# A change to a kernel

A Trainium2 kernel in raw Bass. Each change is traced through the code before it is run; then its result is given, and at the end why.

## The inputs

From the reference program:

~~~python
D_MODEL = 1024
BATCH = 1
SEQ = 256
DEPTH = 2
CHUNK = 64
N_A_LAYERS = DEPTH // 2
N_B_LAYERS = DEPTH - N_A_LAYERS
MIX_WIDTH = D_MODEL
MEM_TOKENS = 256
MEM_HEADS = 4
MEM_WIDTH = D_MODEL // 4
MEM_HEAD_DIM = MEM_WIDTH // MEM_HEADS
A_WIDTH = MIX_WIDTH - MEM_WIDTH
A_HEADS = 4
A_HEAD_DIM = A_WIDTH // A_HEADS
A_CONV = 4
B_HEAD_DIM = 64
B_HEADS = A_WIDTH // B_HEAD_DIM
B_WIDTH = B_HEADS * B_HEAD_DIM
BAND_CHUNKS = 9
BAND = BAND_CHUNKS * CHUNK
KV_PAD = BAND - CHUNK
MAX_REL = 128
REL_SIZE = MAX_REL + CHUNK
D_FF = ((8 * D_MODEL // 3 + 127) // 128) * 128
FFN_CONV = 3
A_IN = 4 * A_WIDTH + 2 * A_HEADS + MEM_WIDTH
B_IN = B_WIDTH + MEM_WIDTH
EPS = 1e-6
D_FF_2 = 2816
N_NORMS = 6
HEAD_DIM = 64
CONV_CH = 512
CONV_K = 31
SWA_HQ = 8
SWA_HKV = 2
SWA_G = SWA_HQ // SWA_HKV
WINDOW = 128
BLK = 128
FOX_H = 16
AB_IN = 2 * CONV_CH + SWA_HQ * HEAD_DIM + 2 * SWA_HKV * HEAD_DIM
AB_OUT = CONV_CH + SWA_HQ * HEAD_DIM
FOX_IN = 3 * FOX_H * HEAD_DIM + FOX_H
NEG = -1e30
def setup_inputs(seed=0):
    out = dict(first_inputs(seed))
    for name, value in second_inputs(seed + 1).items():
        if name != "x":
            out[name + "_2"] = value
    return out
def setup_inputs(seed=0):
    import zlib
    import numpy as np
    out = dict(_drawn_inputs(seed))
    spreads = {}
    factors = {'a_conv_b': 5.126, 'ffn_conv_b': 3.146, 'conv_ln_b_2': 3.628}
    for name, (base, spread) in spreads.items():
        noise = np.random.default_rng([zlib.crc32(name.encode()), seed]).standard_normal(out[name].shape)
        drawn = base * np.exp(spread * noise) if base else spread * noise
        out[name] = __import__('jax').numpy.asarray(drawn.astype(out[name].dtype))
    for name, factor in factors.items():
        out[name] = (out[name] * factor).astype(out[name].dtype)
    return out
~~~

## The kernel

This version passes the check below. Parts that the changes do not touch are left out, as marked.

~~~python
from contextlib import ExitStack
import concourse.bass as bass
from concourse import mybir
F32 = mybir.dt.float32
F32R = mybir.dt.float32r
BF16 = mybir.dt.bfloat16
ALU = mybir.AluOpType
ACT = mybir.ActivationFunctionType
AXX = mybir.AxisListType.X
P = 128
D = 1024
NCH = D // P
SEQ = 256
NTB = SEQ // P
HALF = 512
RING = 10
SLOTE = 1056
# ... lines 18 to 23 left out
A_WIDTH = 768
A_HEADS = 4
A_DH = A_WIDTH // A_HEADS
ACH = A_WIDTH // P
VA = A_DH + 1
DH = 64
B_HEADS = 12
REL = 192
CHUNK = 64
MEM_HEADS = 4
# ... lines 34 to 41 left out
CAUSAL = 3 * P
GATES = 2 * A_HEADS
# ... lines 44 to 53 stand in the diff
    GROUPS[("ffn", f)] = (FFN_AT[f], 4, 512)
def gate_slots(f, s):
    return FFN_AT[f] + 4 + 6 * (s - 1)
def down_slots(f, s):
# ... lines 58 to 74 stand in the diff
POST = 4
FINAL = EV[1]
FREED = {}
def count_releases():
    n = 0
    for name in ORDER:
# ... lines 81 to 85 left out
        if name[0] == "ffn":
            for s in range(1, STEPS):
                for part in range(2):
                    t = gate_slots(name[1], s) + 2 * part
# ... lines 90 to 100 stand in the diff
            [down_slots(name, s) + k for s in range(STEPS) for k in range(2)]
        for t in slots[:-1]:
# ... lines 103 to 112 left out
C_MIX, C_FFN, C_KV, C_FINAL, C_ACW, C_ACB, C_AHG = 0, 16, 32, 40, 48, 96, 108
C_NG2, C_LNG, C_LNB = 128, 224, 228
# ... lines 115 to 123 stand in the diff
    while left:
        n = min(left, P - at % P)
        out.append((at // P, at % P, n))
        at, left = at + n, left - n
    return out
# ... lines 129 to 139 stand in the diff
    return [(0, 256), (256, 512)] if kind.startswith("mem") else [(0, P), (P, CAUSAL)]
def build(nc, x, mem, norm_mix_g, norm_ffn_g, a_w_in, a_gate_b, a_conv_w, a_conv_b, a_head_g, a_w_out,
          kv_norm_g, w_kv, b_w_in, b_rel_bias, b_w_out, mem_w_kv, ffn_w_up, ffn_conv_w, ffn_conv_b,
# ... lines 143 to 146 left out
    with ctx:
# ... lines 148 to 152 left out
        with nc.sbuf_tensor("raw", [P, RING, SLOTE], F32) as raw:
# ... lines 154 to 156 left out
        act_parts = sb("act_parts", [P, 2, NCH, SEQ], F32R)
        with nc.sbuf_tensor("tk", [P, NTB, HALF], F32) as tk:
            pass
        hid_even = sb("hid_even", [P, 2, 2, SEQ], F32R)
        hid_odd = sb("hid_odd", [P, 2, 2, SEQ], F32R)
        rstd = sb("rstd", [P, SEQ])
        with nc.sbuf_tensor("post_g", [P, D], F32) as post_g:
            pass
        mem_out = sb("mem_out", [P, 2, MCH, SEQ], F32R)
        qk = sb("qk", [P, 16, SEQ])
# ... lines 167 to 173 left out
        ident = sb("ident", [P, P])
        mean_c = sb("mean_c", [P, P])
        turn8 = sb("turn8", [P, P])
# ... lines 177 to 196 left out
        rx = sb("rx", [P, NTB])
# ... lines 198 to 200 left out
        with nc.sbuf_tensor("rowf", [FOX_H, 2, CAUSAL], F32R) as rowf:
            pass
        misc = sb("misc", [P, 4 * CAUSAL])
        with nc.sbuf_tensor("aux", [P, B_HEADS * CAUSAL], F32) as aux:
# ... lines 205 to 214 left out
        relb = aux[:, :].rearrange("p (h k) -> p h k", h=B_HEADS)
# ... lines 216 to 226 left out
        qm = qk[:, 14:16, :]
        sqv = tk[:, :, :].rearrange("p b (c t) -> p (b c) t", c=2)
        rstd_c = qk[:, 5, :]
        def diag(j):
            if j < 16:
                return qk[:, 8 + j // 2, j % 2 * P:(j % 2 + 1) * P]
            if j < 30:
                at = (j - 16) // 7 * D + P + (j - 16) % 7 * P
# ... lines 235 to 245 left out
        def act_part(part, c, b):
            return act_parts[:, part, c, b * P:(b + 1) * P]
# ... lines 248 to 251 left out
        rstd2 = rstd[:, :].rearrange("p (a t) -> p a t", a=1).to_broadcast([P, 2, SEQ])
        def hid_whole(s, part):
            return (hid_odd if s % 2 else hid_even)[:, part, :, :]
        def hid_part(s, b, part):
            return hid_whole(s, part)[:, :, b * P:(b + 1) * P]
# ... lines 257 to 263 stand in the diff
            return 4 * NARROW if t in NARROW_SLOTS else 2 * HALF
        two = [ctx.enter_context(nc.psum_tensor(f"two{j}", [P, 1024], F32)) for j in range(4)]
        bank = [two[j // 2][:, j % 2 * 512:(j % 2 + 1) * 512] for j in range(8)]
        acc = [[bank[0], bank[1]], [bank[2], bank[3]]]
# ... lines 268 to 272 left out
        place, before = {}, {}
        for phase, ways in WAYS.items():
# ... lines 275 to 278 left out
        landed = [sem(f"landed{r}") for r in range(RING)]
        hi_done = sem("hi_done")
        lo_done = sem("lo_done")
        w_tm = sem("w_tm")
        w_dn = sem("w_dn")
        pj_full = [sem(f"pj_full{b}") for b in range(NTB)]
        pj_free = [sem(f"pj_free{b}") for b in range(NTB)]
        t_full = [sem(f"t_full{b}") for b in range(NTB)]
        t_free = [sem(f"t_free{b}") for b in range(NTB)]
        acc_full = sem("acc_full")
        xt_full = sem("xt_full")
        ah = sem("ah")
        al = sem("al")
# ... lines 292 to 302 left out
        fp_full = sem("fp_full")
        fp_taken = sem("fp_taken")
        rstd_ps = sem("rstd_ps")
# ... lines 306 to 338 left out
        h_olo = sem("h_olo")
# ... lines 340 to 386 left out
        def cols(c0, c=0, n=1):
            return par[:, c0 + c:c0 + c + n]
        @block.sync
        def _(sp):
            def slot_free(t):
                if t < RING:
                    return
                kind, n = FREED[t - RING]
                sp.wait_ge({"tm": w_tm, "pj": pj_full[1], "gu": gu_full, "fp": fp_full, "dn": w_dn, "acc": acc_full}[kind], n)
            def by_rows(w):
                return w.rearrange("(k p) n -> p k n", p=P)
            def group(name, w, n0):
                a, ns, n = GROUPS[name]
                k, v = NCH // ns, by_rows(w)
                for i in range(ns):
                    slot_free(a + i)
                    sp.dma_start(raw[:, (a + i) % RING, 0:k * n].rearrange("p (k n) -> p k n", k=k),
                                 v[:, i * k:(i + 1) * k, n0:n0 + n]).then_inc(landed[(a + i) % RING], 16)
# ... lines 405 to 448 left out
            def load_relb():
                sp.wait_ge(acc_full, 4 * EV["a"] + 4)
                sp.wait_ge(tab_out, 16)
                sp.dma_start(relb[:, :, 0:P],
                             bass.AP(tensor=tab_dram.tensor, offset=P, ap=[[1, P], [512, B_HEADS], [1, P]])).then_inc(relb_in, 16)
# ... lines 454 to 463 stand in the diff
            for name, n0 in (("ABG", 512), ("ABU", 0), ("ABQ", 1024), ("ABK", 1536)):
                group(name, ab_w_in_2[0], n0)
            out_rows("swa", ab_w_out_2[0])
            def swap_keys():
                for b in range(NTB):
                    sp.wait_ge(t_free[b], TI["ABK"] + 1)
                sp.dma_start(kswap[0:64, :], qk[64:128, 4, :]).then_inc(kswap_in, 16)
                sp.dma_start(kswap[64:128, :], qk[0:64, 4, :]).then_inc(kswap_in, 16)
            swap_keys()
            ffn(3, ffn_w_gate_2[0, 1], 0, ffn_w_up_2[0, 1], 0, ffn_w_down_2[0, 1])
# ... lines 474 to 488 stand in the diff
                for half in range(2):
                    sp.wait_ge(x_upd, 4 * EV[5] + 2 * b + half + 1)
                    sp.dma_start(out[0, b * P:(b + 1) * P, half * HALF:(half + 1) * HALF],
                                 x_tok[:, b, half * HALF:(half + 1) * HALF]).then_inc(stored, 16)
            sp.wait_ge(stored, 16 * 4)
        @block.gpsimd
        def _(pool):
# ... lines 496 to 545 left out
            for h in range(A_HEADS):
                pool.wait_ge(ml_e, h + 1)
                ev = e_sb[:, h % 2, :].rearrange("p (a k) -> p a k", a=3)[:, 0:3:2, :]
                nc.gpsimd.affine_select(out=ev, in_=ev, compare_op=ALU.is_ge, fill=0.0, base=0,
# ... lines 550 to 563 stand in the diff
                    pool.wait_ge(h_max, PAIR0["swa"] + n - 1)
                for half in range(2):
                    slope = 2.0 ** (-8.0 * (2 * n + half + 1) / SWA_HQ)
                    nc.gpsimd.tensor_scalar(swab[:, n % 2, half * CAUSAL:(half + 1) * CAUSAL], dist[:, :],
                                            -slope * DH ** 0.5, None, ALU.mult).then_inc(swab_ready, 1)
# ... lines 569 to 587 left out
        def _(act):
            split = [0]
            def splits(upto):
                while split[0] <= min(upto, SLOTS - 1):
                    t = split[0]
                    act.wait_ge(landed[t % RING], LANDED[t])
                    n = slot_size(t)
                    nc.scalar.copy(w_hi[:, t % RING, 0:n], raw[:, t % RING, 0:n]).then_inc(hi_done, 1)
                    split[0] += 1
# ... lines 597 to 621 left out
            def normed_hi(key, b):
                idx, inst, ni, col = NORMS[key]
                for half in range(2):
                    act.wait_ge(xt_full, 4 * idx + 2 * b + half + 1)
                    for c in range(4 * half, 4 * half + 4):
                        nc.scalar.activation(act_part(0, c, b), acc[b][half][:, c % 4 * P:(c % 4 + 1) * P], ACT.Copy,
                                             scale=cols(col, c)).then_inc(ah, 1)
# ... lines 629 to 646 left out
            def rx_ready(key, b):
                act.wait_ge(rx_done, 2 * NORMS[key][2] + b + 1)
            def whole(name, b):
                act.wait_ge(pj_full[b], GI[name] + 1)
# ... lines 651 to 701 left out
            def to_tk(name, key, b, n=HALF, at=0):
                whole(name, b)
                rx_ready(key, b)
                return nc.scalar.activation(tk[:, b, 0:n], pj[b][:, at:at + n], ACT.Copy, scale=rx[:, b:b + 1])
            def to_values(b, at, lo, n):
                return nc.scalar.activation(vtok[:, b, at:at + n], pj[b][:, lo:lo + n], ACT.Copy, scale=rx[:, b:b + 1])
            def turned(name, dst, b, n):
                act.wait_ge(t_full[b], TI[name] + 1)
                nc.scalar.copy(dst, tb[b][:, 0:n * P].rearrange("p (k t) -> p k t", k=n)).then_inc(t_free[b], 1)
# ... lines 711 to 726 left out
            def pt_copy(phase, n):
                kind, _, _ = PAIRS[phase][n]
                g, w = PAIR0[phase] + n, width(kind)
                act.wait_ge(h_pt, g + 1)
                if g >= 2:
                    act.wait_ge(h_o, g - 1)
                nc.scalar.copy(pt_sb[:, g % 2, :].rearrange("p (a n) -> p a n", a=2)[:, :, 0:w],
                               place[g][:, :].rearrange("p (a n) -> p a n", a=2)[:, :, 0:w]).then_inc(h_ptc, 1)
            def o_hi(phase, n):
                g, (kind, _, c) = PAIR0[phase] + n, PAIRS[phase][n]
                act.wait_ge(h_o, g + 1)
                nc.scalar.copy(out_whole(kind, c, 0), place[g][:, 0:SEQ]).then_inc(h_ohi, 1)
# ... lines 739 to 816 left out
            exps("a_mem", 0)
# ... lines 818 to 824 left out
            exps("a_mem", 1)
# ... lines 826 to 873 left out
            for b in range(NTB):
                for c in range(ACH):
                    if c % 4 == 0:
                        act.wait_ge(ml_t, 2 * b + c // 4 + 1)
                    nc.scalar.activation(act_part(0, c, b), hm_turned(b, c), ACT.Copy, scale=cols(C_AHG, c)).then_inc(ml_yhi, 1)
            splits(45)
# ... lines 880 to 907 stand in the diff
            arrive(EV[1], 2, ACT.Silu)
            ffn(2, False)
# ... lines 910 to 975 left out
                exps("fox", 2 * m)
# ... lines 977 to 979 left out
                exps("fox", 2 * m + 1)
# ... lines 981 to 993 left out
        def _(dve):
            chain = [0]
            split = [0]
            def step(ins):
                chain[0] += 1
                ins.then_inc(dve_step, 1)
                dve.wait_ge(dve_step, chain[0])
            def splits(upto):
                while split[0] <= min(upto, SLOTS - 1):
                    t = split[0]
                    dve.wait_ge(hi_done, t + 1)
                    r, n = t % RING, slot_size(t)
                    nc.vector.tensor_tensor(w_lo[:, r, 0:n], raw[:, r, 0:n], w_hi[:, r, 0:n], ALU.subtract).then_inc(lo_done, 1)
                    split[0] += 1
# ... lines 1008 to 1010 left out
            def rx_ready(key, b):
                dve.wait_ge(rx_done, 2 * NORMS[key][2] + b + 1)
            def normed_lo(key, b):
                idx, inst, ni, col = NORMS[key]
                for half in range(2):
                    dve.wait_ge(ah, 16 * inst + 8 * b + 4 * half + 4)
                    for c in range(4 * half, 4 * half + 4):
                        nc.vector.scalar_tensor_tensor(out=act_part(1, c, b), in0=acc[b][half][:, c % 4 * P:(c % 4 + 1) * P],
                                                       scalar=cols(col, c), in1=act_part(0, c, b), op0=ALU.mult,
                                                       op1=ALU.subtract).then_inc(al, 1)
# ... lines 1021 to 1130 left out
            def turned(name, dst, b, at, n):
                dve.wait_ge(t_full[b], TI[name] + 1)
                return nc.vector.tensor_copy(dst[:, :, b * P:(b + 1) * P],
                                             tb[b][:, at * P:(at + n) * P].rearrange("p (k t) -> p k t", k=n))
# ... lines 1135 to 1181 left out
            def o_lo(phase, n):
                g, (kind, _, c) = PAIR0[phase] + n, PAIRS[phase][n]
                dve.wait_ge(h_ohi, g + 1)
                nc.vector.tensor_tensor(out_whole(kind, c, 1), place[g][:, 0:SEQ], out_whole(kind, c, 0), ALU.subtract).then_inc(h_olo, 1)
# ... lines 1186 to 1348 left out
            for b in range(NTB):
                for c in range(ACH):
                    if c % 4 == 0:
                        dve.wait_ge(ml_yhi, ACH * b + min(c + 4, ACH))
                    nc.vector.scalar_tensor_tensor(out=act_part(1, c, b), in0=hm_turned(b, c), scalar=cols(C_AHG, c),
                                                   in1=act_part(0, c, b), op0=ALU.mult, op1=ALU.subtract).then_inc(ml_ylo, 1)
            splits(45)
# ... lines 1356 to 1378 stand in the diff
            arrive(EV[1], 2)
            ffn(2, False)
            arrive(EV[2], "swa")
            def take_u(b):
                dve.wait_ge(pj_full[b], GI["ABU"] + 1)
# ... lines 1384 to 1387 left out
            def tap(c, j):
                src = apad[:, c, j:j + SEQ]
# ... lines 1390 to 1446 left out
            def f_sums():
                dve.wait_ge(gates_c, 2)
                nc.vector.tensor_scalar(c_sb[:, :, :], st[:, 64:64 + NTB * FOX_H].rearrange("p (b h) -> p b h", b=2), DH ** 0.5,
                                        None, ALU.mult).then_inc(gates_a, 1)
            def f_rows():
                dve.wait_ge(gates_t, 2)
                nc.vector.tensor_copy(pick[:, :], ident[0:FOX_H, 0:FOX_H])
                step(nc.vector.tensor_scalar(rowc[:, :], st[0:FOX_H, SEQ:2 * SEQ], -1.0, None, ALU.mult))
                nc.vector.tensor_copy(rowf[:, 0, 0:P], rowc[:, 0:P])
# ... lines 1456 to 1465 stand in the diff
            take_fvb(0)
            splits(430)
# ... lines 1468 to 1470 left out
            sigmoid_end(2, FOX_H, 0)
            splits(432)
# ... lines 1473 to 1481 stand in the diff
                    o_lo("fox", 2 * m - 2)
                splits(t + 6)
                scores("fox", 2 * m)
                if m:
# ... lines 1486 to 1499 stand in the diff
            arrive(EV["fox"], 5)
            ffn(5, False)
# ... lines 1502 to 1504 left out
        def _(pe):
            def mm(dst, a, w, start, stop):
                return nc.tensor.matmul(dst, a, w, start=start, stop=stop, skip_group_check=True)
            def slot_ready(t):
                pe.wait_ge(lo_done, t + 1)
            def whole_slot(t, k):
                n = slot_size(t) // k
                return [w[:, t % RING, 0:k * n].rearrange("p (k n) -> p k n", k=k) for w in (w_hi, w_lo)]
            def project(name, b):
# ... lines 1514 to 1517 left out
                for k in range(NCH):
# ... lines 1519 to 1521 left out
                    hi, lo = whole_slot(t, per)
# ... lines 1523 to 1549 left out
            def turn(name, b, n, src=None):
                pe.wait_ge(pj_free[b], GI[name] + 1)
                if TI[name]:
                    pe.wait_ge(t_free[b], TI[name])
                src = tk[:, b, :] if src is None else src
                for c in range(n):
                    ins = nc.tensor.transpose(tb[b][:, c * P:(c + 1) * P], src[:, c * P:(c + 1) * P], ident[:, :])
                ins.then_inc(t_full[b], 1)
            def turn_x(key, b):
                idx = NORMS[key][0]
                for half in range(2):
# ... lines 1561 to 1565 left out
                        pe.wait_ge(x_upd, 4 * (idx - 2) + 2 * b + half + 1)
                    for c in range(4):
# ... lines 1568 to 1579 stand in the diff
                def gate_or_up(s, part):
                    n, dst = later(f, s), gate_up(s, part)
                    if s >= 3:
                        pe.wait_ge(ff_hid if part else ff_raw, n - 2)
                    elif s == 2:
                        pe.wait_ge(t_free[part], TI[("ffn", f)] + 1)
                    else:
                        pe.wait_ge(pj_free[part], GI[("ffn", f)] + 1)
                    for i in range(2):
                        t = gate_slots(f, s) + 2 * part + i
                        slot_ready(t)
                        hi, lo = whole_slot(t, 4)
# ... lines 1592 to 1599 left out
                def down(s, b):
# ... lines 1601 to 1606 left out
                    for half in range(2):
                        for k in range(2):
                            t = down_slots(f, s) + k
                            slot_ready(t)
                            hi, lo = whole_slot(t, 2)
# ... lines 1612 to 1616 left out
                            if end:
                                ins.then_inc(acc_full, 1)
                            elif b and half:
                                ins.then_inc(w_dn, 1)
# ... lines 1621 to 1627 stand in the diff
                gate_or_up(1, 1)
                for s in range(1, LAST):
# ... lines 1630 to 1637 left out
            def out_chunk(phase, ready, i, b):
                first, order, _ = OUT[phase]
                c, t = order[i], first + i
# ... lines 1641 to 1647 stand in the diff
                    mm(acc[b][half], a_hi, hi[:, half, :], i == 0, False)
                    mm(acc[b][half], a_hi, lo[:, half, :], False, False)
                    ins = mm(acc[b][half], a_lo, hi[:, half, :], False, end)
                    if end:
                        ins.then_inc(acc_full, 1)
                if b and not end:
                    ins.then_inc(w_dn, 1)
            def project_out(phase, ready, between=None):
# ... lines 1656 to 1682 left out
            def scores(phase, n):
                kind, h0, _ = PAIRS[phase][n]
                g = PAIR0[phase] + n
                if before[g]:
                    pe.wait_ge(h_olo, before[g])
                for half in range(2):
                    h = h0 + half
                    q, k = head_qk(kind, h)
                    dst = place[g][:, half * 512:(half + 1) * 512]
                    if kind == "fox":
# ... lines 1693 to 1704 stand in the diff
                g = PAIR0[phase] + n
                pe.wait_ge(h_p, g + 1)
# ... lines 1707 to 1713 left out
            def values(phase, n):
# ... lines 1715 to 1717 left out
                for half in range(2):
                    dst = place[g][DH * half:DH * (half + 1), :]
                    pt = pt_sb[:, g % 2, half * 512:(half + 1) * 512]
                    nc.tensor.matmul(dst[:, 0:SEQ], head_v(kind, h0 + half, 0), pt[:, 0:SEQ], start=True, stop=False,
                                     skip_group_check=True)
# ... lines 1723 to 1726 left out
            def attention(phase, between=None):
# ... lines 1728 to 1742 left out
            def all_taken(name, last_turn):
                for b in range(NTB):
                    pe.wait_ge(pj_free[b], GI[name] + 1)
                    pe.wait_ge(t_free[b], TI[last_turn] + 1)
# ... lines 1747 to 1860 left out
            def a_ready(c, b):
                if c < ACH:
# ... lines 1863 to 1906 stand in the diff
                    ins = nc.tensor.matmul(bank[i][:, 0:SEQ], diag(j), apad[:, PE_CHUNKS[i], j:j + SEQ], start=j == 0,
                                           stop=j == CONV_K - 1, skip_group_check=True)
# ... lines 1909 to 1951 left out
            def swa_ready(c, b):
                if c < CCH:
                    pe.wait_ge(cv_lo, c + 1)
                else:
                    pe.wait_ge(h_olo, PAIR0["swa"] + c - CCH + 1)
# ... lines 1957 to 1959 left out
            def f_turn():
                pe.wait_ge(gates_a, 2)
# ... lines 1962 to 1991 stand in the diff
            project("FVA", 1)
            fox_part(0, 0, 0)
# ... lines 1994 to 2055 left out
~~~

## The check

Each version is built for the chip and then run in the instruction-level simulator with its race detector on. The run must end, and the outputs must be finite and agree with the reference within bounds. A version can fail by a data race, a semaphore race, a deadlock, NaN or inf, wrong values, a read of memory that it has not written, or a refusal by the build. The simulator fills memory that was never written with NaN and refuses most reads of bytes that still belong to an earlier tile.

## Change 1, to the kernel above

~~~diff
--- before.py
+++ after.py
@@ -44,10 +44,11 @@
 NARROW = 264
 GROUPS = {"M0": (0, 4, 512), "M1": (4, 4, 512), "GQ": (8, 2, NARROW), "VO0": (10, 4, 512), "VO1": (14, 4, 512),
           "QK0": (18, 4, 512), "QK1": (22, 4, 512), "QK2": (26, 4, 512), "VO2": (30, 4, 512),
-          "KV0": (108, 4, 512), "KV1": (112, 4, 512), "KV2": (116, 4, 512), "BIN0": (120, 4, 512), "BIN1": (124, 4, 512),
+          "VA": (108, 4, 512), "VB": (126, 2, 256),
           "ABG": (268, 4, 512), "ABU": (272, 4, 512), "ABQ": (276, 4, 512), "ABK": (280, 2, 256),
           "FV0": (422, 4, 512), "FVB": (426, 2, NARROW), "FVA": (428, 2, NARROW)}
 FOX_PAIRS = 430
+BAND_PARTS = {"QM": 112, "Q0": 114, "Q1": 116, "Q2": 118, "K0": 120, "K1": 122, "K2": 124}
 FFN_AT = [42, 136, 202, 290, 356, 454]
 SLOTS = 520
 for f in range(6):
@@ -58,17 +59,21 @@
     return gate_slots(f, s + 1) + 4 if s < LAST else FFN_AT[f] + 64
 def fox_slots(m, part):
     return FOX_PAIRS + 4 * m + 2 * part
-SPREAD = [0, 1, 2, 3, 4, "fox", 5]
+PARTS = {"VA": list(BAND_PARTS.items()),
+         "FVA": [(("fox", m, part), fox_slots(m, part)) for m in range(4) for part in range(2)]}
+PART_AT = dict(PARTS["VA"] + PARTS["FVA"])
+PI = {name: n for n, name in enumerate(PART_AT)}
+SPREAD = [0, "kv", 1, 2, 3, 4, "fox", 5]
 def later(f, s):
     return LAST * f + s
 NARROW_SLOTS = {a + i for a, ns, n in GROUPS.values() if n == NARROW for i in range(ns)}
 ORDER = ["M0", "M1", "GQ", "VO0", "VO1", "QK0", "QK1", "QK2", "VO2"] + [("ffn", 0)] + \
-        ["KV0", "KV1", "KV2", "BIN0", "BIN1"] + [("ffn", 1)] + [("ffn", 2)] + ["ABG", "ABU", "ABQ", "ABK"] + [("ffn", 3)] + [("ffn", 4)] + \
+        ["VA", "VB"] + [("ffn", 1)] + [("ffn", 2)] + ["ABG", "ABU", "ABQ", "ABK"] + [("ffn", 3)] + [("ffn", 4)] + \
         ["FV0", "FVB", "FVA"] + [("ffn", 5)]
 GI = {name: n for n, name in enumerate(ORDER)}
 TI = {name: n for n, name in enumerate(g for g in ORDER if g not in
-                                       ("VO0", "VO1", "VO2", "KV2", "ABG", "FVB", "FVA", "FV0"))}
-OUT = {"a": (34, [6, 7, 0, 1, 2, 3, 4, 5], 2), "band": (128, [0, 1, 2, 3, 4, 5, 6, 7], 4),
+                                       ("VO0", "VO1", "VO2", "VA", "VB", "ABG", "FVB", "FVA", "FV0"))}
+OUT = {"a": (34, [6, 7, 0, 1, 2, 3, 4, 5], 2), "band": (128, [6, 7, 0, 1, 2, 3, 4, 5], 4),
        "swa": (282, [4, 5, 6, 7, 0, 1, 2, 3], 4), "fox": (446, [0, 1, 2, 3, 4, 5, 6, 7], 4)}
 EVENTS = ["a", 0, "band", 1, 2, "swa", 3, 4, "fox", 5]
 EV = {name: n for n, name in enumerate(EVENTS)}
@@ -90,11 +95,10 @@
                     n += 1
                     FREED[t] = ("tm", n)
                     FREED[t + 1] = ("gu", 2 * later(name[1], s) - 1 + part)
-        if name == "FVA":
-            for i in range(8):
-                n += 1
-                FREED[FOX_PAIRS + 2 * i] = ("tm", n)
-                FREED[FOX_PAIRS + 2 * i + 1] = ("fp", i + 1)
+        for part, t in PARTS.get(name, []):
+            n += 1
+            FREED[t] = ("tm", n)
+            FREED[t + 1] = ("fp", PI[part] + 1)
     n = 0
     for e, name in enumerate(EVENTS):
         slots = [OUT[name][0] + i for i in range(NCH)] if name in OUT else \
@@ -115,9 +119,9 @@
 C_FCW = [256, 384]
 C_FCB = [256 + 66, 384 + 66]
 C_CW, C_CB = 512, 636
-NORMS = {"a": (1, 1, 0, C_MIX), 0: (2, 2, 1, C_FFN), "kv": (3, 3, 2, C_KV), "band": (3, 4, 2, C_MIX + 8),
-         1: (4, 5, 3, C_FFN + 8), 2: (5, 6, 5, C_NG2), "swa": (6, 7, 6, C_NG2 + 16), 3: (7, 8, 7, C_NG2 + 32),
-         4: (8, 9, 8, C_NG2 + 48), "fox": (9, 10, 9, C_NG2 + 64), 5: (10, 11, 10, C_NG2 + 80)}
+NORMS = {"a": (1, 1, 0, C_MIX), 0: (2, 2, 1, C_FFN), "kv": (3, 3, 2, C_KV), "band": (3, 4, 2, C_MIX + 8), "kv2": (3, 5, 2, C_KV),
+         1: (4, 6, 3, C_FFN + 8), 2: (5, 7, 5, C_NG2), "swa": (6, 8, 6, C_NG2 + 16), 3: (7, 9, 7, C_NG2 + 32),
+         4: (8, 10, 8, C_NG2 + 48), "fox": (9, 11, 9, C_NG2 + 64), 5: (10, 12, 10, C_NG2 + 80)}
 N_FINAL = 4
 def a_head_rows(h):
     at, left, out = h * A_DH, A_DH, []
@@ -129,11 +133,11 @@
 def pairs(kind, heads, chunk):
     return [(kind, 2 * j, chunk + j) for j in range(heads // 2)]
 PAIRS = {"a_mem": pairs("mem0", MEM_HEADS, 6),
-         "band": pairs("band", B_HEADS, 0) + pairs("mem1", MEM_HEADS, 6),
+         "band": pairs("mem1", MEM_HEADS, 6) + pairs("band", B_HEADS, 0),
          "swa": pairs("swa", SWA_HQ, 4),
          "fox": pairs("fox", FOX_H, 0)}
 PAIR0 = {"a_mem": 0, "band": 2, "swa": 10, "fox": 14}
-WAYS = {"a_mem": (0, 0), "band": (0, 1, 2, 3) * 2, "swa": (1, 2, 3, 1), "fox": (0, 1, 3, 0, 1, 3, 2, 3)}
+WAYS = {"a_mem": (0, 0), "band": (3, 3, 0, 1, 3, 1, 2, 3), "swa": (1, 2, 3, 1), "fox": (0, 1, 3, 0, 1, 3, 2, 3)}
 def width(kind):
     return 512 if kind.startswith("mem") else CAUSAL
 def cuts(kind):
@@ -257,7 +261,9 @@
         def out_whole(kind, c, part):
             if kind == "fox" and c < 4:
                 return fox_parts[:, part, c, :]
-            if kind == "mem0":
+            if kind == "band" and c < 2:
+                return hid_odd[:, part, c, :]
+            if kind.startswith("mem"):
                 return mem_out[:, part, c - ACH, :]
             return act_parts[:, part, c, :]
         def slot_size(t):
@@ -454,10 +460,19 @@
                 sp.dma_start(relb[:, :, P:CAUSAL],
                              bass.AP(tensor=tab_dram.tensor, offset=0, ap=[[1, P], [512, B_HEADS], [1, 2 * P]])).then_inc(relb_in, 16)
             ffn(0, ffn_w_up[0], DFF, ffn_w_up[0], 0, ffn_w_down[0], {4: load_relb})
+            def part_rows(name, w, n0):
+                for i in range(2):
+                    t = PART_AT[name] + i
+                    slot_free(t)
+                    sp.dma_start(raw[:, t % RING, 0:2 * HALF].rearrange("p (k n) -> p k n", k=4),
+                                 by_rows(w)[:, 4 * i:4 * i + 4, n0:n0 + SEQ]).then_inc(landed[t % RING], 16)
+            group("VA", w_kv, A_WIDTH)
+            part_rows("QM", b_w_in[0], A_WIDTH)
             for j in range(3):
-                group(f"KV{j}", w_kv, j * HALF)
-            for j in range(2):
-                group(f"BIN{j}", b_w_in[0], j * HALF)
+                part_rows(f"Q{j}", b_w_in[0], j * SEQ)
+            for j in range(3):
+                part_rows(f"K{j}", w_kv, j * SEQ)
+            group("VB", w_kv, A_WIDTH + HALF)
             out_rows("band", b_w_out[0])
             ffn(1, ffn_w_up[1], DFF, ffn_w_up[1], 0, ffn_w_down[1])
             ffn(2, ffn_w_gate_2[0, 0], 0, ffn_w_up_2[0, 0], 0, ffn_w_down_2[0, 0])
@@ -474,15 +489,9 @@
             ffn(4, ffn_w_gate_2[1, 0], 0, ffn_w_up_2[1, 0], 0, ffn_w_down_2[1, 0])
             for name, n0 in (("FV0", 2048), ("FVB", 2824), ("FVA", 2560)):
                 group(name, fox_w_in_2[0], n0)
-            fv = by_rows(fox_w_in_2[0])
             for m in range(4):
                 for part in range(2):
-                    for i in range(2):
-                        t = fox_slots(m, part) + i
-                        n0 = part * D + m * SEQ
-                        slot_free(t)
-                        sp.dma_start(raw[:, t % RING, 0:2 * HALF].rearrange("p (k n) -> p k n", k=4),
-                                     fv[:, 4 * i:4 * i + 4, n0:n0 + SEQ]).then_inc(landed[t % RING], 16)
+                    part_rows(("fox", m, part), fox_w_in_2[0], part * D + m * SEQ)
             out_rows("fox", fox_w_out_2[0])
             ffn(5, ffn_w_gate_2[1, 1], 0, ffn_w_up_2[1, 1], 0, ffn_w_down_2[1, 1])
             for b in range(NTB):
@@ -550,14 +559,13 @@
                                         pattern=[[0, 2], [1, P]], channel_multiplier=-1).then_inc(ml_mask, 1)
             def gain_row(vec):
                 pool.dma_start(post_g[:, :], spread(vec, D)).then_inc(gain_in, 16)
-            pool.wait_ge(acc_full, 4 * EV["a"] + 4)
-            gain_row(final_g)
             pool.wait_ge(relb_in, 32)
             for half in (0, 2):
                 v = relb[CHUNK:P, :, half * P + CHUNK:(half + 1) * P]
                 ins = nc.gpsimd.memset(v, NEG)
             ins.then_inc(vec_const, 1)
             pool.wait_ge(acc_full, 4 * EV["band"] + 4)
+            gain_row(final_g)
             nc.gpsimd.memset(apad[:, :, 0:CONV_K - 1], 0.0).then_inc(vec_const, 1)
             def alibi(n):
                 if n >= 2:
@@ -880,28 +888,74 @@
             arrive(EV["a"], 0, ACT.Silu)
             ffn(0, True)
             arrive(EV[0], "kv", None)
-            def take_kv(j, b):
-                name = f"KV{j}"
-                if j == 0:
-                    ins = to_tk(name, "kv", b)
-                elif j == 1:
-                    to_tk(name, "kv", b, SEQ)
-                    ins = to_values(b, 0, SEQ, SEQ)
-                else:
-                    whole(name, b)
-                    ins = to_values(b, SEQ, 0, HALF)
-                ins.then_inc(pj_free[b], 1)
-            for j in range(3):
+            def take_v(name, b, at, n):
+                whole(name, b)
+                rx_ready("kv", b)
+                to_values(b, at, 0, n).then_inc(pj_free[b], 1)
+            def hi_chunk(key, c, b):
+                nc.scalar.activation(act_part(0, c, b), acc[b][c // 4][:, c % 4 * P:(c % 4 + 1) * P], ACT.Copy,
+                                     scale=cols(NORMS[key][3], c)).then_inc(ah, 1)
+            def band_hi(b):
+                if b == 0:
+                    whole("VA", 0)
+                for c in range(NCH):
+                    if b and c % 2 == 0:
+                        act.wait_ge(w_tm, FREED[108 + c // 2][1]) if c < 6 else whole("VA", 1)
+                    hi_chunk("band", c, b)
+            def keys_hi(half):
+                act.wait_ge(fp_full, PI["Q2"] + 1) if half else act.wait_ge(w_tm, FREED[PART_AT["Q2"]][1])
                 for b in range(NTB):
-                    take_kv(j, b)
-                    if j == 2:
-                        normed_hi("band", b)
-                    splits(GROUPS[f"KV{j}"][0] + 9 + 2 * b)
-            for j in range(2):
-                for b in range(NTB):
-                    to_tk(f"BIN{j}", "band", b).then_inc(pj_free[b], 1)
-                    splits(GROUPS[f"BIN{j}"][0] + 9 + 2 * b)
-            attention("band", lambda n: splits(137) if n == 1 else None)
+                    for c in range(4 * half, 4 * half + 4):
+                        hi_chunk("kv2", c, b)
+            take_v("VA", 0, 0, HALF)
+            band_hi(0)
+            splits(115)
+            band_hi(1)
+            take_v("VA", 1, 0, HALF)
+            splits(117)
+            exps("band", 0)
+            splits(119)
+            pt_copy("band", 0)
+            o_hi("band", 0)
+            splits(120)
+            keys_hi(0)
+            splits(121)
+            keys_hi(1)
+            splits(122)
+            exps("band", 1)
+            splits(123)
+            pt_copy("band", 1)
+            splits(124)
+            exps("band", 2)
+            o_hi("band", 1)
+            splits(125)
+            exps("band", 3)
+            splits(126)
+            pt_copy("band", 2)
+            exps("band", 4)
+            splits(127)
+            pt_copy("band", 3)
+            o_hi("band", 2)
+            splits(128)
+            take_v("VB", 0, HALF, SEQ)
+            pt_copy("band", 4)
+            o_hi("band", 3)
+            splits(129)
+            take_v("VB", 1, HALF, SEQ)
+            exps("band", 5)
+            o_hi("band", 4)
+            splits(130)
+            exps("band", 6)
+            pt_copy("band", 5)
+            splits(131)
+            o_hi("band", 5)
+            pt_copy("band", 6)
+            exps("band", 7)
+            splits(133)
+            o_hi("band", 6)
+            pt_copy("band", 7)
+            splits(135)
+            o_hi("band", 7)
             splits(141)
             arrive(EV["band"], 1, ACT.Silu)
             ffn(1, True)
@@ -1356,23 +1410,79 @@
             arrive(EV["a"], 0)
             ffn(0, True)
             arrive(EV[0], "kv")
-            for j in range(2):
-                splits(115 + 4 * j)
+            def lo_chunk(key, c, b):
+                nc.vector.scalar_tensor_tensor(out=act_part(1, c, b), in0=acc[b][c // 4][:, c % 4 * P:(c % 4 + 1) * P],
+                                               scalar=cols(NORMS[key][3], c), in1=act_part(0, c, b), op0=ALU.mult,
+                                               op1=ALU.subtract).then_inc(al, 1)
+            def band_lo(b):
+                for c in range(NCH):
+                    if c % 4 == 0:
+                        dve.wait_ge(ah, 16 * NORMS["band"][1] + 8 * b + c + 4)
+                    lo_chunk("band", c, b)
+            def keys_lo(half):
                 for b in range(NTB):
-                    splits(GROUPS[f"KV{j}"][0] + 9 + 2 * b)
-                    turned(f"KV{j}", qk[:, 6:10, :] if j == 0 else qk[:, 10:12, :], b, 0, 4 - 2 * j).then_inc(t_free[b], 1)
-            normed_lo("band", 0)
+                    dve.wait_ge(ah, 16 * NORMS["kv2"][1] + 8 * half + 4 * b + 4)
+                    for c in range(4 * half, 4 * half + 4):
+                        lo_chunk("kv2", c, b)
+            def take_part(name, src, dst):
+                dve.wait_ge(fp_full, PI[name] + 1)
+                nc.vector.tensor_tensor(dst, src.rearrange("p (k t) -> p k t", k=2), rstd2, ALU.mult).then_inc(fp_taken, 1)
+            band_lo(0)
+            splits(115)
+            band_lo(1)
+            dve.wait_ge(rstd_ps, SPREAD.index("kv") + 1)
+            step(nc.vector.tensor_copy(rstd[:, :], bank[6][:, 0:SEQ]))
+            splits(116)
+            take_part("QM", bank[7], qm)
+            splits(117)
+            scores("band", 0)
+            splits(118)
+            take_part("Q0", bank[4], qk[:, 0:2, :])
+            probs("band", 0)
+            splits(119)
+            take_part("Q1", bank[5], qk[:, 2:4, :])
+            o_lo("band", 0)
+            splits(120)
+            keys_lo(0)
+            scores("band", 1)
+            splits(121)
+            keys_lo(1)
+            take_part("Q2", bank[4], qk[:, 4:6, :])
+            splits(122)
+            probs("band", 1)
+            splits(123)
+            take_part("K0", bank[5], qk[:, 6:8, :])
+            splits(124)
+            scores("band", 2)
+            o_lo("band", 1)
             splits(125)
-            normed_lo("band", 1)
+            take_part("K1", bank[4], qk[:, 8:10, :])
+            scores("band", 3)
+            probs("band", 2)
+            splits(126)
+            scores("band", 4)
+            probs("band", 3)
+            splits(127)
+            take_part("K2", bank[5], qk[:, 10:12, :])
+            o_lo("band", 2)
+            probs("band", 4)
+            splits(128)
+            o_lo("band", 3)
             splits(129)
-            for b in range(NTB):
-                turned("BIN0", qk[:, 0:4, :], b, 0, 4).then_inc(t_free[b], 1)
-                splits(131 + 2 * b)
-            for b in range(NTB):
-                turned("BIN1", qk[:, 4:6, :], b, 0, 2)
-                turned("BIN1", qm, b, 2, 2).then_inc(t_free[b], 1)
+            scores("band", 5)
+            o_lo("band", 4)
+            splits(130)
+            scores("band", 6)
+            probs("band", 5)
+            splits(131)
+            probs("band", 6)
+            o_lo("band", 5)
+            scores("band", 7)
+            splits(133)
+            probs("band", 7)
+            o_lo("band", 6)
             splits(135)
-            attention("band", lambda n: splits(137) if n == 1 else None)
+            o_lo("band", 7)
             splits(141)
             arrive(EV["band"], 1)
             ffn(1, True)
@@ -1456,10 +1566,8 @@
                 step(nc.vector.tensor_copy(rowf[:, 0, P:CAUSAL], rowc[:, :]))
                 nc.vector.tensor_tensor(rowf[:, 1, 0:P], rowc[:, 0:P], rowf[:, 0, 0:P], ALU.subtract)
                 nc.vector.tensor_tensor(rowf[:, 1, P:CAUSAL], rowc[:, :], rowf[:, 0, P:CAUSAL], ALU.subtract).then_inc(gates_m, 1)
-            def take_part(m, part):
-                dve.wait_ge(fp_full, 2 * m + part + 1)
-                nc.vector.tensor_tensor(qk[:, 8 * part + 2 * m:8 * part + 2 * m + 2, :],
-                                        bank[4 + part].rearrange("p (k t) -> p k t", k=2), rstd2, ALU.mult).then_inc(fp_taken, 1)
+            def take_pair(m, part):
+                take_part(("fox", m, part), bank[4 + part], qk[:, 8 * part + 2 * m:8 * part + 2 * m + 2, :])
             dve.wait_ge(rstd_ps, SPREAD.index("fox") + 1)
             step(nc.vector.tensor_copy(rstd[:, :], acc[0][0][:, 0:SEQ]))
             splits(429)
@@ -1473,9 +1581,9 @@
             f_sums()
             splits(433)
             f_rows()
-            take_part(0, 0)
+            take_pair(0, 0)
             splits(435)
-            take_part(0, 1)
+            take_pair(0, 1)
             for m in range(4):
                 t = fox_slots(m, 0)
                 if m:
@@ -1486,14 +1594,14 @@
                     o_lo("fox", 2 * m - 1)
                 splits(t + 7)
                 if m < 3:
-                    take_part(m + 1, 0)
+                    take_pair(m + 1, 0)
                 scores("fox", 2 * m + 1)
                 splits(t + 8)
                 probs("fox", 2 * m)
                 probs("fox", 2 * m + 1)
                 splits(t + 9)
                 if m < 3:
-                    take_part(m + 1, 1)
+                    take_pair(m + 1, 1)
             o_lo("fox", 6)
             o_lo("fox", 7)
             splits(459)
@@ -1568,12 +1676,27 @@
                         ins = nc.tensor.transpose(acc[b][half][:, c * P:(c + 1) * P],
                                                   x_tok[:, b, (4 * half + c) * P:(4 * half + c + 1) * P], ident[:, :])
                     ins.then_inc(xt_full, 1)
-            def spread_rstd(key):
+            def spread_rstd(key, dst):
                 for b in range(NTB):
                     pe.wait_ge(rx_done, 2 * NORMS[key][2] + b + 1)
-                    ins = nc.tensor.matmul(acc[0][0][:, b * P:(b + 1) * P], rx[:, b:b + 1].to_broadcast([P, P]), ident[:, :],
+                    ins = nc.tensor.matmul(dst[:, b * P:(b + 1) * P], rx[:, b:b + 1].to_broadcast([P, P]), ident[:, :],
                                            start=True, stop=True, skip_group_check=True)
                 ins.then_inc(rstd_ps, 1)
+            def part(name, dst, i, normed=None):
+                t = PART_AT[name] + i
+                slot_ready(t)
+                hi, lo = whole_slot(t, 4)
+                for k in range(4):
+                    c = 4 * i + k
+                    if normed:
+                        pe.wait_ge(ah, normed(c))
+                        pe.wait_ge(al, normed(c))
+                    for j in range(2):
+                        d, w = dst[:, j * SEQ:(j + 1) * SEQ], slice(j * P, (j + 1) * P)
+                        mm(d, hi[:, k, w], act_parts[:, 0, c, :], c == 0 and j == 0, False)
+                        mm(d, hi[:, k, w], act_parts[:, 1, c, :], False, False)
+                        ins = mm(d, lo[:, k, w], act_parts[:, 0, c, :], False, c == NCH - 1)
+                ins.then_inc(fp_full if i else w_tm, 1)
             def ffn(f, conv):
                 def turn_hid(b):
                     turn(("ffn", f), b, 4 if conv else 2, gu_t[b] if conv else hid_t[b])
@@ -1621,7 +1744,7 @@
                 turn_x(f, 0)
                 first_project(("ffn", f), 0, f, lambda: turn_x(f, 1))
                 first_project(("ffn", f), 1, f)
-                spread_rstd(f)
+                spread_rstd(f, acc[0][0])
                 turn_hid(0)
                 gate_or_up(1, 0)
                 turn_hid(1)
@@ -1641,7 +1764,7 @@
                 slot_ready(t)
                 ready(c, b)
                 hi, lo = whole_slot(t, 2)
-                kind = "mem0" if phase == "a" and c >= ACH else phase
+                kind = "mem" if phase in ("a", "band") and c >= ACH else phase
                 a_hi, a_lo = (out_whole(kind, c, part)[:, b * P:(b + 1) * P] for part in range(2))
                 end = i == NCH - 1
                 for half in range(2):
@@ -1693,12 +1816,11 @@
                         for part in range(2):
                             nc.tensor.matmul(dst[:, 0:CAUSAL], pick[:, h:h + 1].to_broadcast([FOX_H, P]), rowf[:, part, :],
                                              start=part == 0, stop=False, skip_group_check=True)
+                    if kind == "band":
+                        nc.tensor.matmul(dst[:, 0:CAUSAL], turn8[:, :], relb[:, h, :], start=True, stop=False, skip_group_check=True)
                     for b, (lo, hi) in enumerate(cuts(kind)):
-                        ins = nc.tensor.matmul(dst[:, lo:hi], q[:, b * P:(b + 1) * P], k[:, 0:hi - lo], start=kind != "fox",
-                                               stop=kind != "band", skip_group_check=True)
-                        if kind == "band":
-                            ins = nc.tensor.matmul(dst[:, lo:hi], turn8[:, :], relb[:, h, lo:hi], start=False, stop=True,
-                                                   skip_group_check=True)
+                        ins = nc.tensor.matmul(dst[:, lo:hi], q[:, b * P:(b + 1) * P], k[:, 0:hi - lo],
+                                               start=kind not in ("fox", "band"), stop=True, skip_group_check=True)
                 ins.then_inc(h_s, 1)
             def turns(phase, n):
                 kind, _, _ = PAIRS[phase][n]
@@ -1863,44 +1985,89 @@
                     pe.wait_ge(ml_ylo, ACH * b + c + 1)
             project_out("a", a_ready, {2: turn_heads})
             ffn(0, True)
+            def band_normed(c):
+                return 16 * NORMS["band"][1] + NCH + c + 1
+            def keys_normed(c):
+                return 16 * NORMS["kv2"][1] + 8 * (c // 4) + 4 + c % 4 + 1
+            def band_part(name, dst, i):
+                if i == 0 and name in ("Q2", "K0", "K1", "K2"):
+                    pe.wait_ge(fp_taken, PI[name] - 1)
+                part(name, dst, i, {"QM": band_normed, "K0": keys_normed}.get(name))
+            def band_out(i, b):
+                if i == 0:
+                    pe.wait_ge(h_olo, PAIR0["band"] + (6 if b else 3))
+                out_chunk("band", lambda c, b: pe.wait_ge(h_olo, PAIR0["band"] + (c - 6 if c >= 6 else c + 2) + 1), i, b)
             turn_x("kv", 0)
-            first_project("KV0", 0, "kv", lambda: turn_x("kv", 1))
-            first_project("KV0", 1, "kv")
-            turn("KV0", 0, 4)
-            project("KV1", 0)
-            turn("KV0", 1, 4)
-            project("KV1", 1)
-            turn("KV1", 0, 2)
-            project("KV2", 0)
-            turn("KV1", 1, 2)
-            project("KV2", 1)
-            first_project("BIN0", 0, "band")
-            first_project("BIN0", 1, "band")
-            turn("BIN0", 0, 4)
-            project("BIN1", 0)
-            turn("BIN0", 1, 4)
-            project("BIN1", 1)
-            turn("BIN1", 0, 4)
-            turn("BIN1", 1, 4)
-            all_taken("BIN1", "BIN1")
+            first_project("VA", 0, "kv", lambda: turn_x("kv", 1))
+            first_project("VA", 1, "kv")
+            spread_rstd("kv", bank[6])
+            band_part("QM", bank[7], 0)
+            band_part("QM", bank[7], 1)
+            pe.wait_ge(pj_free[0], GI["VA"] + 1)
+            band_part("Q0", bank[4], 0)
+            pe.wait_ge(fp_taken, PI["QM"] + 1)
+            scores("band", 0)
+            band_part("Q0", bank[4], 1)
+            pe.wait_ge(pj_free[1], GI["VA"] + 1)
+            band_part("Q1", bank[5], 0)
+            turns("band", 0)
+            band_part("Q1", bank[5], 1)
+            values("band", 0)
+            band_part("Q2", bank[4], 0)
+            band_part("Q2", bank[4], 1)
+            scores("band", 1)
+            band_part("K0", bank[5], 0)
+            band_part("K0", bank[5], 1)
+            turns("band", 1)
+            band_part("K1", bank[4], 0)
+            values("band", 1)
             pe.wait_ge(vec_const, 1)
-            def last_of_pairs(phase, n):
-                return lambda: [stage(phase, n + k) for k, stage in ((1, turns), (0, values)) if n + k < len(PAIRS[phase])]
-            def attention_start(phase):
-                last = len(PAIRS[phase])
-                for n in range(last):
-                    scores(phase, n)
-                    if n >= 1:
-                        turns(phase, n - 1)
-                    if n >= 2:
-                        values(phase, n - 2)
+            pe.wait_ge(fp_taken, PI["K0"] + 1)
+            scores("band", 2)
+            band_part("K1", bank[4], 1)
+            scores("band", 3)
+            band_part("K2", bank[5], 0)
+            turns("band", 2)
+            pe.wait_ge(fp_taken, PI["K1"] + 1)
+            scores("band", 4)
+            band_part("K2", bank[5], 1)
+            turns("band", 3)
+            values("band", 2)
+            project("VB", 0)
+            turns("band", 4)
+            values("band", 3)
+            pe.wait_ge(fp_taken, PI["K2"] + 1)
+            project("VB", 1)
+            scores("band", 5)
+            values("band", 4)
+            band_out(0, 0)
+            band_out(1, 0)
+            for b in range(NTB):
+                pe.wait_ge(pj_free[b], GI["VB"] + 1)
+            scores("band", 6)
+            band_out(2, 0)
+            band_out(3, 0)
+            turns("band", 5)
+            band_out(4, 0)
+            values("band", 5)
+            scores("band", 7)
+            turns("band", 6)
+            band_out(0, 1)
+            band_out(1, 1)
+            band_out(2, 1)
+            values("band", 6)
+            turns("band", 7)
+            band_out(3, 1)
+            band_out(5, 0)
+            values("band", 7)
+            band_out(6, 0)
+            band_out(7, 0)
+            for i in range(4, NCH):
+                band_out(i, 1)
+            ffn(1, True)
+            ffn(2, False)
             def pair_ready(phase, first):
                 return lambda c, b: pe.wait_ge(h_olo, PAIR0[phase] + c - first + 1)
-            attention_start("band")
-            pe.wait_ge(h_olo, PAIR0["band"] + 6)
-            project_out("band", pair_ready("band", 0), {1: last_of_pairs("band", 6), 3: last_of_pairs("band", 7)})
-            ffn(1, True)
-            ffn(2, False)
             def conv_taps(i, lo, hi):
                 for j in range(lo, hi):
                     pe.wait_ge(diags, CONV_K * i + j + 1)
@@ -1962,30 +2129,22 @@
                 for b in range(NTB):
                     ins = nc.tensor.transpose(st[0:FOX_H, SEQ + b * P:SEQ + (b + 1) * P], c_sb[:, b, :], ident[:, :])
                 ins.then_inc(gates_t, 1)
-            def fox_part(m, part, i):
-                dst, t = bank[4 + part], fox_slots(m, part) + i
+            def fox_part(m, which, i):
+                name = ("fox", m, which)
                 if i == 0 and m:
-                    pe.wait_ge(fp_taken, 2 * m + part - 1)
+                    pe.wait_ge(fp_taken, PI[name] - 1)
                 if i == 0 and m == 0:
-                    pe.wait_ge(pj_free[part], GI["FVA"] + 1)
-                slot_ready(t)
-                hi, lo = whole_slot(t, 4)
-                for k in range(4):
-                    for j in range(2):
-                        c, d, w = 4 * i + k, dst[:, j * SEQ:(j + 1) * SEQ], slice(j * P, (j + 1) * P)
-                        mm(d, hi[:, k, w], act_parts[:, 0, c, :], c == 0 and j == 0, False)
-                        mm(d, hi[:, k, w], act_parts[:, 1, c, :], False, False)
-                        ins = mm(d, lo[:, k, w], act_parts[:, 0, c, :], False, c == NCH - 1)
-                ins.then_inc(fp_full if i else w_tm, 1)
+                    pe.wait_ge(pj_free[which], GI["FVA"] + 1)
+                part(name, bank[4 + which], i)
             def fox_scores(n):
-                pe.wait_ge(fp_taken, 2 * (n // 2) + 2)
+                pe.wait_ge(fp_taken, PI[("fox", n // 2, 1)] + 1)
                 scores("fox", n)
             def fox_out(i, b):
                 out_chunk("fox", pair_ready("fox", 0), i, b)
             turn_x("fox", 0)
             first_project("FV0", 0, "fox", lambda: turn_x("fox", 1))
             first_project("FV0", 1, "fox")
-            spread_rstd("fox")
+            spread_rstd("fox", acc[0][0])
             project("FVB", 0)
             project("FVB", 1)
             project("FVA", 0)
~~~

### Trace

**Step 1. The hunks in order.**
- GROUPS, BAND_PARTS, PARTS, PI, SPREAD, ORDER, TI, OUT: KV0–2 and BIN0–1 become VA (108–111), seven two-slot parts (112–125) and VB (126–127). Band output stays at slots 128–135, with chunk order 6, 7, 0 to 5.
- `count_releases`: each part frees its first slot by `w_tm`, its second by `fp_full`.
- NORMS: "kv2" is instance 5 and later instances move by one.
- PAIRS, WAYS: the mem1 pairs come first; ways are (3,3,0,1,3,1,2,3).
- `out_whole`: band chunks 0 and 1 go to `hid_odd`, mem chunks to `mem_out`.
- sync: `part_rows` loads. pool: `gain_row(final_g)` moves after band output.
- scalar, vector, tensor: band becomes hand-ordered streams. The bias matmul comes first in `scores`, and fox uses the shared `part`.

**Step 2. Release counts.** Do the counts match the tensor order? VA's releases come first, then QM, Q0, Q1, Q2, K0, K1, K2, then VB. The tensor stream issues VA b=1, then the parts in that order, each with i=0 before i=1, then VB b=1. PI runs 0..6 for band and 7..14 for fox, and both `fp_full` and `fp_taken` are counted in that order. They agree.

**Step 3. Norm counts.** "band" starts at 64 and `band_normed(c)` = 64+8+c+1, the b=1 increment of chunk c. "kv2" starts at 80. `keys_hi(half)` emits b=0 then b=1, four chunks each, so `keys_normed(5)` = 80+8+4+1+1 = 94 is b=1, chunk 5. ffn 1 starts at 96. Exact.

**Step 4. Overwrites of `act_parts`.** `band_hi(0)` follows `whole("VA", 0)`. For b=1 it follows `FREED[108 + c // 2]`, then `whole("VA", 1)`. `keys_hi(0)` follows Q2's first half, the last reader of chunks 0–3; `keys_hi(1)` follows `fp_full` of Q2. Could a head output overwrite keys still being read? Chunks 0 and 1 land in `hid_odd`; `o_hi("band", 4)`, the first into `act_parts`, comes after `take_v("VB", 1, ...)`, so VB has finished.

**Step 5. PSUM.** Bank 6 holds the rstd spread and bank 7 holds QM. Scores 0 overwrites both after `fp_taken` 1, and the rstd copy precedes that take. Banks 4 and 5 alternate Q0, Q1, Q2, K0, K1, K2 under `PI[name] - 1`: Q2 waits for 2, K0 for 3, K1 for 4, K2 for 5. Each is the take of the bank's previous content. Banks 0–3 hold the transposed x until `keys_lo(1)`; scores 2 waits for `fp_taken` 5, which lies behind it. For `band_out(0, 0)` into banks 0 and 1, `h_olo` 5 means pairs 0–2 are done. Scores 6 uses banks 4 and 5 after both `pj_free` waits for VB. Clean.

**Step 6. `post_g` against `mem_out`.** `post_g` is opened and released just before `mem_out`, so the two can share bytes, and mem1 now writes `mem_out` in band. The moved `gain_row` stands after `pool.wait_ge(acc_full, 4 * EV["band"] + 4)`, past the last read. This move protects those bytes.

**Step 7. The bias matmul.** `start` now belongs to the 384-column bias product, and the two query products accumulate onto it. The Trainium skill's PSUM page says an unflagged matmul adds where the bits are set. The bits are set by the bias on those columns, so the sum holds.

**Step 8. Streams to VB.** Can the three streams block one another? A split of slot t on ACT needs slot t−10 released, and DVE follows through `hi_done`.
- First trip: ACT has splits(117). PE runs Q0 from 114, scores 0, Q0 from 115, Q1 from 116, turns 0. DVE's splits(118) waits for ACT past `exps 0`, and DVE has already done `scores 0`. It moves.
- Middle: K0 needs 120 and 121; ACT splits both before `exps 1` and DVE before `probs 1`. K2's second half needs 125, split before `pt_copy 2` on ACT. PE's turns 2 comes before it. It moves.
- VB needs 127: ACT splits(127) before `pt_copy 3`, DVE before `take_part("K2", ...)`. It moves.

Whether 108–111 are split on DVE before `band_lo(0)` rests on left-out lines of `ffn` and `arrive`; no claim is made.

**Step 9. Streams from pair 5.** PE: `scores 5`, `values 4`, `band_out(0, 0)` with slot 128, `band_out(1, 0)` with 129, VB waits, `scores 6`, `band_out(2, 0)`, `band_out(3, 0)`, `turns("band", 5)`. `out_chunk` has `t = first + i`, so `band_out(3, 0)` waits in `slot_ready(131)`: `lo_done` ≥ 132.

ACT at that point: `splits(130)`, `exps("band", 6)`, `pt_copy("band", 5)`, and only then `splits(131)`. The loop runs `while split[0] <= min(upto, SLOTS - 1)`, so splits(130) ends with slot 130 done and 131 untouched. `pt_copy("band", 5)` has g = 7 and waits `h_pt` ≥ 8, which needs the transposes of pair 5.

The cycle: PE waits for the low part of 131; DVE makes it in `splits(131)` only after `hi_done` ≥ 132; ACT gives that only after `pt_copy 5`; that waits for `turns 5`, which PE issues after `band_out(3, 0)`.

**Step 10. Could anything break the cycle?** Could the queue run turns 5 early? The Trainium skill's TensorE page says only weight loads are pulled ahead; matmuls stay in program order, and the wait blocks the stream. Could slot 131 be split elsewhere? `pt_copy`, `o_hi` and `take_v` are printed and contain no split. `exps` is left out, but the removed `attention("band", lambda n: splits(137) if n == 1 else None)` passes splits in separately, and the ACT and DVE streams here call splits between stages. Might an `h_pt` surplus help? One count per pair fits `g + 1`, and turns 0–4 bring it to 7.

**Step 11. The next place.** PE's `band_out(4, 0)` needs slot 132 before `values("band", 5)`. ACT's `o_hi("band", 5)` waits for those values and stands before `splits(133)`, the first call reaching 132. It is the same pattern again, hidden behind the first.

**Step 12. Weighing.** Counts, banks and buffer sharing close. The wait cycle at slot 131 depends on no timing: every schedule reaches it, and no race, wrong value or unwritten read was found before it. The forecast is a hang in the band phase, with PE in `slot_ready(131)`, ACT in `pt_copy("band", 5)` and DVE at or before `splits(131)`. The remaining doubt is the left-out body of `exps`.

Verdict before the run: it deadlocks (chance of passing: 10 in 100).

### Result

The version failed with a data race.

~~~text
PsumBankConflict: PSUM bank conflict (core 0): Activation READ(two1) and the earlier DVE READ(two1) both use PSUM bank 2, partitions 0-31, and nothing orders them: the earlier instruction is DVE instruction #398 and engine Activation is only synchronized with DVE instructions through #396.
Prior Instruction I-4457 : DVE TensorScalarPtr out=[dt.float32r@act_parts_set+2944:[[4096, 128], [1, 128]]] in=[dt.float32@two1_set+384:[[1024, 128], [1, 128]], dt.float32@par_set+35:[[640, 128], [1, 1]], dt.float32r@act_parts_set+896:[[4096, 128], [1, 128]]] op0=AluOpType.mult reverse0=False op1=AluOpType.subtract reverse1=False apply_transpose=False is_tensor_scalar_addr=False is_scalar_tensor_tensor=True is_tensor_tensor_scan=False negate_second_output=False  update:S[al]++1
Current Instruction I-1927 : ACT Activation wait:S[w_tm]>=49 out=[dt.float32r@act_parts_set+128:[[4096, 128], [1, 128]]] in=[dt.float32@two1_set:[[1024, 128], [1, 128]], 0, dt.float32@par_set+8:[[640, 128], [1, 1]], 0] func=ActivationFunctionType.Copy  update:S[ah]++1
~~~

## Trying a fix

The message pairs ACT's band chunk 0, block 1 (`par` 8, `wait:S[w_tm]>=49`) with DVE's kv chunk 3, block 1 (`par` 35, `two1` offset 384). Both read bank 2. In `band_hi(1)` the new wait on `FREED[108]` shows that PE finished chunks 0 and 1, hence DVE only through #396; #398 may still read. It protects `act_parts`, not the bank. Chunk 4 has the same slip in bank 3: slot 110 covers chunks 4 and 5, not 6 and 7. Each block-1 bank needs its four kv low parts finished: `al` 60, then 64. A wait on `al` supplies that and keeps the `w_tm` waits. The cycles of steps 9 and 11 lie behind it: ACT must split 131 and 132 before `pt_copy("band", 5)`, and DVE 132 before `o_lo("band", 5)`.

~~~diff
--- before.py
+++ after.py
@@ -900,4 +900,6 @@
                     whole("VA", 0)
                 for c in range(NCH):
+                    if b and c % 4 == 0:
+                        act.wait_ge(al, 16 * NORMS["kv"][1] + 8 + c + 4)
                     if b and c % 2 == 0:
                         act.wait_ge(w_tm, FREED[108 + c // 2][1]) if c < 6 else whole("VA", 1)
@@ -945,8 +947,7 @@
             exps("band", 5)
             o_hi("band", 4)
-            splits(130)
+            splits(132)
             exps("band", 6)
             pt_copy("band", 5)
-            splits(131)
             o_hi("band", 5)
             pt_copy("band", 6)
@@ -1475,5 +1476,5 @@
             scores("band", 6)
             probs("band", 5)
-            splits(131)
+            splits(132)
             probs("band", 6)
             o_lo("band", 5)
~~~

DVE's kv low parts need nothing from `band_hi(1)`, so waiting for 60 and 64 closes both bank conflicts without a cycle. Slots 131 and 132 reuse those of 121 and 122, released before `values("band", 4)`, so ACT can split them after `o_hi("band", 4)`. DVE then serves `band_out(3, 0)` and `band_out(4, 0)` before `o_lo("band", 5)`. The remaining risk is a further conflict or a wait in left-out lines; a pass is somewhat more likely than not. Chance of passing: 66 in 100.

The patched version passed the check.

The pass confirms that the patched version has neither bank conflict nor a hang; it was not run on a chip. No run tested a hunk alone, so the cycle over the slots is shown by the code only. The `al` waits cure the race and give up ACT's start after two chunks of a bank. The cause says "ACT must split 131 and 132 before `pt_copy("band", 5)`"; for 132, before `o_hi("band", 5)` is enough.

## Why change 1 failed

The deciding rule, in the message and on the Trainium skill's PSUM page, is bank × quadrant, reads against reads included. Where the two reads overlap, a chip raises `PSUM_COLLISION` and can return wrong data; whether they overlap here is not run.

Before the change, `normed_hi("band", b)` ran after KV2's `whole(name, b)`, which stood behind every low part of the block.

The trace in hindsight. Step 5 closed PSUM with "Clean" after following bank owners and takes. For banks 0–3, which hold the transposed x until `keys_lo(1)`, it checked only the next writers, scores 2 and `band_out(0, 0)`. It left the order between two readers of one bank unchecked. Step 4 quoted the deciding gate, `FREED[108 + c // 2]`, but tested it for overwrites of `act_parts` alone. Setting two chunks per VA slot against four chunks per bank in `acc[b][c // 4]` shows the gap.

Steps 9 to 11 name a wait cycle that the printed order supports: slot 131 behind `pt_copy("band", 5)`, slot 132 behind `o_hi("band", 5)`. The race ended the run first, so the hang is not run. The patched version lacks it: ACT calls `splits(132)` before `exps("band", 6)`, and DVE calls it before `o_lo("band", 5)`. Step 12's statement that the banks close was false, and its forecast of a hang missed the fault that came first; that no race had been found was a true report of an incomplete search.

To carry over. When a coarse wait is replaced by per-slot waits, compare the chunks that each wait covers with the chunks in the PSUM bank: ScalarE and VectorE reads of one bank and quadrant need an order even at different columns.
